# A change to a kernel

A Trainium2 kernel in Tile. Each change is traced through the code before it is run; then its result is given, and at the end why.

## The inputs

From the reference program:

~~~python
D_MODEL = 1024
BATCH = 1
SEQ = 1024
DEPTH = 1
CTX_LEN = 256
GRID_W = 64
CONV_K = 4
NORM_EPS = 1e-6
LRU_W = 1024
LRU_BLOCKS = 8
LRU_BW = LRU_W // LRU_BLOCKS
LRU_C = 8.0
GDN_HEADS = 8
GDN_DK = 128
GDN_DV = 128
GDN_CHUNK = 64
GDN_QKV = 2 * GDN_HEADS * GDN_DK + GDN_HEADS * GDN_DV
GDN_SCALE = GDN_DK ** -0.5
SSD_INNER = 1024
SSD_HEADDIM = 64
SSD_HEADS = SSD_INNER // SSD_HEADDIM
SSD_GROUPS = 2
SSD_STATE = 128
SSD_CHUNK = 128
SSD_XBC = SSD_INNER + 2 * SSD_GROUPS * SSD_STATE
N_BRANCH = 3
BRANCH_W = 1024
N_GROUPS = 4
EXPERTS_PER_GROUP = 8
N_EXPERTS = N_GROUPS * EXPERTS_PER_GROUP
TOP_K = 2
EXPERT_FF = 512
MOE_BLOCK = 128
IN_SIZES = (LRU_W, LRU_W, GDN_QKV, GDN_HEADS * GDN_DV, 2 * GDN_HEADS, 2 * GDN_HEADS,
            SSD_INNER, SSD_XBC, 2 * SSD_HEADS, N_BRANCH * D_MODEL)
IN_WIDTH = sum(IN_SIZES)
kernel_name = "hybrid_lru_gdn_ssd_hmoe_dit"
~~~

The reference program's inputs, by name, type and shape:

~~~text
x: float32 [1, 1024, 1024]
c: float32 [1, 1024]
ctx: float32 [1, 256, 1024]
c_ctx: float32 [1024]
w_mod: float32 [1, 1024, 6144]
b_mod: float32 [1, 6144]
norm1_w: float32 [1, 1024]
norm2_w: float32 [1, 1024]
w_in: float32 [1, 1024, 11840]
lru_conv_w: float32 [1, 4, 1024]
lru_conv_b: float32 [1, 1024]
lru_wa: float32 [1, 2, 8, 128, 128]
lru_ba: float32 [1, 2, 1024]
lru_wi: float32 [1, 2, 8, 128, 128]
lru_bi: float32 [1, 2, 1024]
lru_lambda: float32 [1, 2, 1024]
gdn_conv_w: float32 [1, 4, 3072]
gdn_a_log: float32 [1, 2, 8]
gdn_dt_bias: float32 [1, 2, 8]
gdn_norm_w: float32 [1, 128]
ssd_conv_w: float32 [1, 4, 1536]
ssd_conv_b: float32 [1, 1536]
ssd_a_log: float32 [1, 2, 16]
ssd_dt_bias: float32 [1, 2, 16]
ssd_d: float32 [1, 2, 16]
ssd_norm_w: float32 [1, 1024]
w_branch: float32 [1, 3, 1024, 1024]
w_out: float32 [1, 1024, 1024]
router_group_w: float32 [1, 1024, 4]
router_group_b: float32 [1, 4]
router_expert_w: float32 [1, 1024, 32]
router_expert_b: float32 [1, 32]
expert_w1: float32 [1, 32, 1024, 512]
expert_w3: float32 [1, 32, 1024, 512]
expert_w2: float32 [1, 32, 512, 1024]
final_norm_w: float32 [1024]
~~~

## The kernel

This version passes the check below. Parts that the changes do not touch are left out, as marked.

~~~python
from collections import deque
from contextlib import ExitStack
import numpy as np
import concourse.bacc as bacc
import concourse.bass as bass
import concourse.tile as tile
from concourse import mybir
from concourse.bass_utils import run_bass_kernel_spmd
F32 = mybir.dt.float32
F32R = mybir.dt.float32r
I32 = mybir.dt.int32
U32 = mybir.dt.uint32
# ... lines 13 to 16 left out
DRAM = bass.MemoryType.DRAM
P = 128
D = 1024
KT = D // P
# ... lines 21 to 31 left out
RAWS = 7
WB = 3
# ... lines 34 to 115 left out
CFIRST = True
CM = None
# ... lines 118 to 127 left out
        self.used = {}
# ... lines 129 to 198 left out
    def tile(self, shape, dt, tag=None, name=None, bufs=None):
        kw = {k: v for k, v in (("tag", tag), ("bufs", bufs)) if v}
        t = self.p.tile(shape, dt, name=name, **kw)
        q = self.old.setdefault(tag or name, deque())
        n = bufs or self.kw.get("bufs", 1)
        self.clk.avail[t.tensor.name] = self.clk.used.get(q.popleft(), 0.0) if tag and len(q) == n else self.floor
        q.append(t.tensor.name)
        self.names.append(t.tensor.name)
        return t
# ... lines 208 to 223 left out
class Core:
# ... lines 225 to 232 left out
        self.flags = set()
        self.live = [0, 0]
        self.gates = 0
    def pool(self, name, bufs=1, **kw):
        return self.ctx.enter_context(self.clk.pool(self.tc, name=name, bufs=bufs, **kw))
    def consts(self):
# ... lines 239 to 241 left out
        self.ident = cp.tile([P, P], F32, name="ident")
# ... lines 243 to 279 left out
    def mmblock(self, ps, hi, lo, rhs, n, mid=None, kouter=False, gate=None):
# ... lines 281 to 295 left out
    def run(self, jobs):
        for j in jobs:
# ... lines 298 to 301 left out
            hi, lo = self.ws.get()
# ... lines 303 to 328 left out
    def tick(self, idle=False):
# ... lines 330 to 343 left out
        if idle and not moved and self.post:
            later = [r + m for _, r, m in self.post if r + m > clk.now]
            assert later, "side tasks wait for each other"
            clk.t["tensor"] = min(later) + 1e-6
    def add(self, gen, first=False, margin=None):
        self.post.insert(0 if first else len(self.post), [gen, 0.0, MARGIN if margin is None else margin])
    def wait(self, *flags):
        while not all(f in self.flags for f in flags):
            yield True
    def take(self, pool, tag, n=1):
        while pool.used[tag] + n > pool.bufs[tag]:
            yield True
        pool.used[tag] += n
    def until(self, *flags):
        while not all(f in self.flags for f in flags):
# ... lines 359 to 394 left out
                    ps = self.aux.tile([P, 512], F32, tag="aux", name="pmr")
# ... lines 396 to 405 left out
    def start(self, xp):
# ... lines 407 to 432 left out
        for T in (4, 6):
# ... lines 434 to 452 left out
            ps = self.aux.tile([P, 512], F32, tag="aux", name="pst")[:, :len(xs) * P]
# ... lines 454 to 459 left out
        pt = pm[0]
# ... lines 461 to 470 left out
        def put(ps, h, k, c0, n, col, i):
            tmp = xp.tile([P, 512], F32, tag="tmp", name="tmp", bufs=3)[:, :n]
            hi, lo = [a[:, k, c0:c0 + n] for a in h]
            sc = dict(func=AF.Identity, scale=s1[:, k, col:col + 1], bias=m0[:, k, col:col + 1])
# ... lines 475 to 531 left out
        for _ in self.softplus(self.sp4, nl, lc, [P, 16], "lsp"):
# ... lines 533 to 535 left out
    def lru_conv(self, b, ps, wts):
# ... lines 537 to 541 left out
        yield from self.wait(("lx", b))
# ... lines 543 to 547 left out
        yield from self.wait(("ls", b, 0), ("ls", b, 1))
# ... lines 549 to 553 left out
        yield from self.wait(("ly", b))
# ... lines 555 to 558 left out
    def lru_scan(self, b, d, u, wts, hs):
# ... lines 560 to 568 left out
                pg = self.aux.tile([P, 512], F32, tag="aux", name="psg")
# ... lines 570 to 573 left out
        if b:
            yield from self.wait(("lt", b - 1, d))
        if d:
            yield from self.wait(("lg", b, 0))
# ... lines 578 to 596 left out
        yield from self.wait(("la", b, 1 - d))
# ... lines 598 to 651 left out
    def smalls(self, ps, n, t0, lat):
# ... lines 653 to 662 left out
        for i, v in enumerate(views):
            pa = self.aux.tile([P, 512], F32, tag="aux", name="pa")
# ... lines 665 to 679 left out
        if lat:
            yield from self.wait(("sm", False))
        ts = slice(t0, t0 + nt)
        nc.scalar.activation(out=t["beta"][:, ts, :], in_=raw[:, 0:nt, 0:16], func=AF.Sigmoid)
        for pre, c0, w, r0 in (("g", 16, 16, 0), ("s", 32, 32, 16)):
# ... lines 685 to 694 left out
            nc.vector.tensor_tensor(out=t[pre + "lo"][:, ts, :], in0=gn, in1=hi.bitcast(F32), op=ALU.subtract)
# ... lines 696 to 699 left out
                pc = self.aux.tile([P, 512], F32, tag="aux", name="pc")
# ... lines 701 to 705 left out
            pt = self.aux.tile([P, 512], F32, tag="aux", name="pt")
# ... lines 707 to 736 left out
    def ssd_block(self, b, ps, n, lat, dst, flag):
# ... lines 738 to 741 left out
        chan, tok, col = dst
# ... lines 743 to 757 left out
        if tok is not None:
            for t0 in range(0, n // P, 4):
                m = min(4, n // P - t0)
                yield from self.room()
                pt = self.aux.tile([P, 512], F32, tag="aux", name="ptr")
# ... lines 763 to 779 left out
        ps = self.aux.tile([P, 512], F32, tag="aux", name="pss")
        nc.tensor.matmul(ps, lhsT=bt, rhs=xd.rearrange("p a b -> p (a b)"), start=True, stop=True)
# ... lines 782 to 785 left out
    def ssd_ctx_jobs(self, g):
        ids = [BB + g] + [XB + 4 * g + i for i in range(4)]
        st = {}
        def states():
            yield from self.wait(("sm", False), *[("sc", b) for b in ids])
# ... lines 791 to 799 left out
        def done(b, ps, lat):
            if not st:
                if g:
                    self.until(("sst", 0))
                st["xs"] = self.sc.tile([P, 2, 512], F32, tag="xs", name="xsc")
                st["bt"] = self.sc.tile([P, 2, P], F32, tag="bt", name="btc")
# ... lines 806 to 817 left out
    def ssd_intra(self, g, T, s, t0):
# ... lines 819 to 823 left out
        pc = self.aux.tile([P, 512], F32, tag="aux", name="pcb")
# ... lines 825 to 832 left out
        for q in range(2):
            h0 = 8 * g + 4 * q
            gm = sp.tile([P, 4, 4, P], F32R, tag=f"gm{s}", name="gm")
# ... lines 836 to 844 left out
            pa = self.aux.tile([P, 512], F32, tag="aux", name="parg")
# ... lines 846 to 849 left out
            for h in range(4):
                nc.scalar.activation(out=t1[:, h, :], in_=cb[:, 0, :], func=AF.Copy,
                                     scale=t["ssp"][:, T + 2, h0 + h:h0 + h + 1])
# ... lines 853 to 863 left out
        py = self.aux.tile([P, 512], F32, tag="aux", name="py")
# ... lines 865 to 869 left out
    def ssd_scan(self, g, d, t0):
# ... lines 871 to 873 left out
        st = self.sst[g][d]
        sv = st.rearrange("p (a b) -> p a b", b=64)
        xs, ya = t0["xs"], t0["ya"]
        for k in range(8):
# ... lines 878 to 883 left out
            yield from self.wait(("si", g, T))
            ps = self.aux.tile([P, 512], F32, tag="aux", name="pcs")
# ... lines 886 to 894 left out
                ps = self.aux.tile([P, 512], F32, tag="aux", name="pss")
                nc.tensor.matmul(ps, lhsT=t0["bt"][:, T, :], rhs=xd.rearrange("p a b -> p (a b)"), start=True,
                                 stop=True)
# ... lines 898 to 901 left out
    def ssd_group(self, g, t0):
# ... lines 903 to 909 left out
        yield from self.wait(("ss", g, 0), ("ss", g, 1))
        self.flags.add(("sg", g))
    def ssd_gate(self, b, ps, ya):
# ... lines 913 to 920 left out
        for t0 in (0, 4):
            pt = self.aux.tile([P, 512], F32, tag="aux", name="ptz")
# ... lines 923 to 929 left out
    def ssd_final(self, g, ya):
        nc = self.nc
        sp = self.sp
        yield from self.wait(*[("sz", SZ + 4 * g + c) for c in range(4)])
        ss = sp.tile([P, 8], F32, tag="ss", name="ss")
        for T in range(8):
# ... lines 936 to 941 left out
        for T in range(8):
# ... lines 943 to 946 left out
        for c in range(4):
            yield from self.take(sp, "cv")
            o = sp.tile([P, SEQ], F32, tag="cv", name="o")
            ov = o.rearrange("p (r w) -> p w r", w=GW)
            for t0 in (0, 4):
                pt = self.aux.tile([P, 512], F32, tag="aux", name="pto")
                for i in range(4):
                    nc.tensor.transpose(pt[:, i * P:(i + 1) * P], ya[:, t0 + i, c * P:(c + 1) * P], self.ident)
                nc.scalar.activation(out=ov[:, 8 * t0:8 * t0 + 32, :], in_=pt.rearrange("p (w r) -> p w r", r=ROWS),
                                     func=AF.Copy, scale=self.pp["snw"][:, 4 * g + c:4 * g + c + 1])
                yield
            nc.sync.dma_start(out=self.br[2][4 * g + c], in_=o)
            sp.used["cv"] -= 1
        self.flags.add(("sf", g))
    def ssd_jobs(self, g, n):
# ... lines 962 to 974 left out
        def group():
            yield from self.wait(("sm", True), ("sst", g), *[("sl", b) for b in ids])
            if g:
                yield from self.wait(("sf", g - 1))
            t["ya"] = self.sp.tile([P, 8, 512], F32, tag="ya", name="ya")
            yield from self.ssd_group(g, t)
        def zs(b, ps, lat):
            self.add(self.ssd_gate(b, ps, t["ya"]))
        return [begin] + [(b, "lat", done) for b in ids] + [lambda: self.add(group())] + self.gate_jobs(n) + \
# ... lines 984 to 994 stand in the diff
            b |= dict.fromkeys([n for n in parts if n[0] == "u" or n[2] == "1"], 1)
            b |= {f"{n}{d}": 1 for d in range(2) for n in ("k2", "w", "S")}
        return BufPool(self.clk, tc, "gdn", b)
    def gdn_fixed(self, lat):
        nc = self.nc
        self.Yf = self.gx.tile([P, 2, 8, P], F32, name="Yf")
        nc.vector.memset(self.Yf, 0.0)
        self.tri = self.gx.tile([P, 2, 32], F32, name="tri")
        for q in range(4):
# ... lines 1004 to 1011 stand in the diff
        if n == CTX:
            yield
        self.nc.scalar.activation(out=out, in_=out, func=AF.Silu)
        yield
        self.flags.add(flag)
    def gdn_keys(self, bt, norms=True, keys=True):
        nc = self.nc
        g = self.gd
        yield from self.room()
        pk = self.aux.tile([P, 512], F32, tag="aux", name="pk")
        for e in range(4):
            nc.tensor.transpose(pk[:, e * P:(e + 1) * P], bt.kT(e), self.ident)
        if keys:
            bt.kt = g.tile([P, 4, P], F32, tag="kt", name="kt")
            nc.scalar.activation(out=bt.kt.rearrange("p t c -> p (t c)"), in_=pk, func=AF.Copy)
        if norms:
            jk = g.tile([P, 4, P], F32, tag="jk", name="jk")
            nc.scalar.activation(out=jk.rearrange("p t c -> p (t c)"), in_=pk, func=AF.Square)
            sk = g.tile([P, 4], F32, tag="sm", name="sk")
            nc.vector.tensor_reduce(out=sk, in_=jk, axis=AX.X, op=ALU.add)
            nc.vector.tensor_scalar(out=sk, in0=sk, scalar1=EPS, scalar2=None, op0=ALU.add)
            bt.nr = g.tile([P, 4], F32, tag="sm", name="nr")
            nc.scalar.activation(out=bt.nr, in_=sk, func=AF.Sqrt)
            nc.vector.reciprocal(out=sk, in_=sk)
            bt.D = g.tile([P, 2, 4], F32, tag="D", name="D")
# ... lines 1037 to 1039 left out
    def gdn_values(self, bt):
        nc = self.nc
        g = self.gd
        yield from self.room()
        pv = self.aux.tile([P, 512], F32, tag="aux", name="pv")
        for e in range(4):
            nc.tensor.transpose(pv[:, e * P:(e + 1) * P], bt.vT(e), self.ident)
        bt.vp = g.tile([P, 4, P], F32, tag="vp", name="vp")
        nc.vector.tensor_tensor(out=bt.vp, in0=pv.rearrange("p (t c) -> p t c", c=P),
                                in1=bt.nr.unsqueeze(2).to_broadcast([P, 4, P]), op=ALU.mult)
        yield
    def gdn_decays(self, bt):
        nc = self.nc
        g = self.gd
        pa = yield from self.bank("parg")
        for d in range(2):
            sg = 1 if d == 0 else -1
# ... lines 1057 to 1062 stand in the diff
                                        channel_multiplier=-sg)
# ... lines 1064 to 1069 stand in the diff
        yield
        if bt.lat:
            yield from self.wait(("gb", QB + bt.h))
            yield from self.room()
# ... lines 1074 to 1079 stand in the diff
        yield from self.room()
        pk = self.aux.tile([P, 4, P], F32, tag="aux", name="pkk")
        for e in range(4):
            nc.tensor.matmul(pk[:, e, :], lhsT=bt.kT(e), rhs=bt.kT(e), start=True, stop=True)
        nc.vector.tensor_tensor(out=dec, in0=pk, in1=dec, op=ALU.mult)
        yield
        yield from self.gdn_blocks(bt, dec)
        if bt.lat:
            yield from self.room()
            pq = self.aux.tile([P, 512], F32, tag="aux", name="pq")
            for e in range(4):
                nc.tensor.transpose(pq[:, e * P:(e + 1) * P], bt.qT(e), self.ident)
            jk = g.tile([P, 4, P], F32, tag="jk", name="jk")
            nc.scalar.activation(out=jk.rearrange("p t c -> p (t c)"), in_=pq, func=AF.Square)
            f = bt.T // 4
            if f == 0:
                bt.t["ssq"] = g.tile([P, 8], F32, tag="ssq", name="ssq")
            nc.vector.tensor_reduce(out=bt.t["ssq"][:, 4 * f:4 * f + 4], in_=jk, axis=AX.X, op=ALU.add)
            yield
    def gdn_blocks(self, bt, A):
# ... lines 1100 to 1102 left out
        if "B" not in bt.t:
            if n and n != 50:
                yield from self.wait(("gbd", n - 1))
            bt.t["B"] = [self.gd.tile(sh, F32, tag=nm, name=nm) for nm, sh in
                         (("Bd", [P, 2, 8, 32]), ("B32", [P, 8, 32]), ("B64", [P, 8, 64]))]
        Bd, B32, B64 = bt.t["B"]
        def put(out, d, r, c):
            nc.vector.tensor_tensor(out=out[r], in0=A[r, :, c], op=ALU.mult,
                                    in1=bt.D[r, d, :].unsqueeze(2).to_broadcast([r.stop - r.start, 4, c.stop - c.start]))
        for d in range(2):
            for q in range(4):
                r = slice(32 * q, 32 * q + 32)
                put(Bd[:, d, es, :], d, r, r)
            yield
        o = Bd[:, :, es, :]
        nc.vector.tensor_tensor(out=o, in0=o, in1=self.tri.unsqueeze(2).to_broadcast([P, 2, 4, 32]), op=ALU.mult)
        for d, a, b in ((0, 0, 1), (0, 2, 3), (1, 1, 0), (1, 3, 2)):
            put(B32[:, es, :], d, slice(32 * a, 32 * a + 32), slice(32 * b, 32 * b + 32))
        yield
        for d in range(2):
            put(B64[:, es, :], d, slice(64 * d, 64 * d + 64), slice(64 - 64 * d, 128 - 64 * d))
        yield
    def gdn_pre(self, bts):
# ... lines 1126 to 1129 left out
        for bt in bts:
            self.add(batch(bt))
        yield from self.wait(*[("ga", bt.id) for bt in bts])
        self.add(self.gdn_inverse(bts))
    def gdn_inverse(self, bts):
        nc = self.nc
        g = self.gd
        aux = self.aux
# ... lines 1138 to 1143 left out
        Bd, B32, B64 = bts[0].t["B"]
        Bo = t("Bo", 32)
# ... lines 1146 to 1172 left out
        Yq = t("Yq", 32)
# ... lines 1174 to 1177 left out
        Zq = t("Zq", 32)
# ... lines 1179 to 1188 left out
        p1 = aux.tile([P, 2, 8, 32], F32, tag="aux", name="p1")
# ... lines 1190 to 1194 left out
        py = aux.tile([P, 2, 8, 32], F32, tag="aux", name="py")
# ... lines 1196 to 1201 left out
        if bts[0].h:
            yield from self.wait(("gop", bts[0].id - 2, 1))
        Yf = self.Yf
        for i, bt in enumerate(bts):
# ... lines 1206 to 1219 left out
        p2 = aux.tile([P, 8, 32], F32, tag="aux", name="p2")
# ... lines 1221 to 1229 left out
        pb = yield from self.bank("po")
        po = pb[:, 0:2 * P].rearrange("p (a b) -> p a b", b=32)
        yield from self.room()
        pz = aux.tile([P, 8, 32], F32, tag="aux", name="pz")
# ... lines 1234 to 1252 left out
        p3 = aux.tile([P, 8, 64], F32, tag="aux", name="p3")
# ... lines 1254 to 1257 left out
        P3 = flat(t("Bq", 32)).rearrange("p (e c) -> p e c", c=64)
        nc.scalar.activation(out=P3, in_=p3, func=AF.Copy)
        yield
        yield from self.room()
        p4 = aux.tile([P, 8, 64], F32, tag="aux", name="p4")
# ... lines 1263 to 1268 left out
        g.used["Bq"] -= 1
        yield
        for bt in bts:
            self.flags.add(("gi", bt.id))
    def gdn_ops(self, bt, d, p, first=False):
        nc = self.nc
        g = self.gd
        W = None
        if not first:
            kg = g.tile([P, 4, P], F32, tag="jk", name="ktg")
            for e in range(4):
                nc.scalar.activation(out=kg[:, e, :], in_=bt.kt[:, e, :], func=AF.Copy, scale=bt.col("ge1", d, e))
            yield
            yield from self.room()
            pw = self.aux.tile([P, 4, P], F32, tag="aux", name="pw")
            for e in range(4):
                nc.tensor.matmul(pw[:, e, :], lhsT=kg[:, e, :], rhs=bt.Yf[:, d, e, :], start=True, stop=True)
            W = g.tile([P, 4, P], F32, tag=f"WT{p}{d}", name="WT")
            nc.scalar.activation(out=W, in_=pw, func=AF.Copy)
            yield
        yield from self.room()
        pu = self.aux.tile([P, 4, P], F32, tag="aux", name="pu")
        for e in range(4):
            nc.tensor.matmul(pu[:, e, :], lhsT=bt.Yf[:, d, e, :], rhs=bt.vp[:, e, :], start=True, stop=True)
        u = g.tile([P, 4, P], F32, tag=f"uD{p}{d}", name="uD")
        for e in range(4):
            nc.scalar.activation(out=u[:, e, :], in_=pu[:, e, :], func=AF.Copy, scale=bt.D[:, d, e:e + 1])
        yield
        bt.op[d] = (W, u)
    def gdn_head_ops(self, h, bts):
        if h > 1:
            yield from self.wait(("gch", h - 2))
        yield from self.wait(("gpre", h))
        for bt in bts:
            yield from self.gdn_keys(bt, norms=False)
        self.flags.add(("gkt", h))
        yield from self.wait(("gb", VB + h), *[("gop", 2 * h - 2, 1)] * (h > 0))
        for bt in bts:
            yield from self.gdn_values(bt)
        self.gd.used["vc"] -= 1
# ... lines 1309 to 1317 stand in the diff
            self.add(block(b, ps))
        def block(b, ps):
            yield from self.take(self.sc, "gv")
            u = self.sc.tile([P, CTX], F32, tag="gv", name="gv")
            yield from self.gdn_block(b - QB, ps, CTX, u, ("gc", b))
            self.nc.sync.dma_start(out=self.kvd[b - KB], in_=u)
            self.sc.used["gv"] -= 1
        return [(x + h, "ctx", done) for h in range(8) for x in (KB, VB)]
    def gdn_ctx_jobs(self):
        bts = {}
        def load(n, hb):
            a = self.gd.tile([P, 4, 2, P], F32, tag=n + "c", name="kvc")
# ... lines 1330 to 1333 left out
        def begin():
            for hb in (0, 4):
                t = {"k": load("k", hb)}
                bts[hb] = [Batch(self, t, False, T, hb, hb // 2 + T) for T in range(2)]
                self.add(pre(hb))
        def pre(hb):
            yield from self.take(self.gd, "vc")
            bts[hb][0].t["v"] = load("v", hb)
            if hb:
                yield from self.wait(("gp", hb - 4))
            yield from self.gdn_pre(bts[hb])
            for bt in bts[hb]:
                yield from self.gdn_values(bt)
            self.gd.used["vc"] -= 1
            self.flags.add(("gp", hb))
            yield from self.wait(*[("gi", bt.id) for bt in bts[hb]])
            for d in range(2):
                if hb:
                    yield from self.wait(("gs", hb - 4, d))
                for k in range(2):
                    yield from self.gdn_ops(bts[hb][k if d == 0 else 1 - k], d, k, k == 0)
                self.add(scan(hb, d))
            self.flags.add(("gop", 100 + hb // 2, 1))
        def scan(hb, d):
            nc, g = self.nc, self.gd
            S = g.tile([P, 4, P], F32, tag=f"S{d}", name="Sc")
            for k in range(2):
                bt = bts[hb][k if d == 0 else 1 - k]
                W, w = bt.op[d]
                k2 = g.tile([P, 4, P], F32, tag=f"k2{d}", name="k2")
                for e in range(4):
                    nc.scalar.activation(out=k2[:, e, :], in_=bt.kt[:, e, :], func=AF.Copy, scale=bt.col("ge2", d, e))
                if k:
                    yield
                    yield from self.room()
                    pw = self.aux.tile([P, 4, P], F32, tag="aux", name="pws")
                    for e in range(4):
                        nc.tensor.matmul(pw[:, e, :], lhsT=W[:, e, :], rhs=S[:, e, :], start=True, stop=True)
                    u, w = w, g.tile([P, 4, P], F32, tag=f"w{d}", name="w")
                    for e in range(4):
                        nc.vector.scalar_tensor_tensor(out=w[:, e, :], in0=pw[:, e, :], scalar=bt.D[:, d, e:e + 1],
                                                       in1=u[:, e, :], op0=ALU.mult, op1=ALU.add)
                yield
                yield from self.room()
                ps = self.aux.tile([P, 4, P], F32, tag="aux", name="pds")
                for e in range(4):
                    nc.tensor.matmul(ps[:, e, :], lhsT=k2[:, e, :], rhs=w[:, e, :], start=True, stop=True)
                if k == 0:
                    nc.vector.tensor_copy(out=S, in_=ps)
                else:
                    for e in range(4):
                        nc.vector.scalar_tensor_tensor(out=S[:, e, :], in0=S[:, e, :], scalar=bt.col("ge3", d, e),
                                                       in1=ps[:, e, :], op0=ALU.mult, op1=ALU.add)
                yield
            nc.scalar.dma_start(out=self.sgd[hb:hb + 4, d].rearrange("h p c -> p h c"), in_=S)
            self.flags.add(("gs", hb, d))
        return [begin]
    def gdn_chain(self, h, bts, og):
        nc = self.nc
        g = self.gd
        if h > 1:
            yield from self.wait(("gch", h - 2))
        st = [g.tile([P, P], F32, tag="S", name="S") for _ in range(2)]
        for d in range(2):
            nc.sync.dma_start(out=st[d], in_=self.sgd[h, d])
# ... lines 1399 to 1451 stand in the diff
        g = self.gd
        def part(x, c):
# ... lines 1454 to 1460 stand in the diff
            ms = g.tile([P, 4], F32, tag="ms", name="ms")
            nc.vector.tensor_reduce(out=ms, in_=jk, axis=AX.X, op=ALU.add)
            nc.vector.tensor_scalar(out=ms, in0=ms, scalar1=1.0 / P, scalar2=EPS * EPS * P, op0=ALU.mult, op1=ALU.add)
            m2 = ms.rearrange("p (q c) -> p q c", c=2)
            nc.vector.scalar_tensor_tensor(out=m2, in0=part(bts[0].t["ssq"], 2), scalar=EPS * P, in1=m2, op0=ALU.mult,
# ... lines 1466 to 1472 stand in the diff
            yield from self.room()
            pt = self.aux.tile([P, 512], F32, tag="aux", name="pot")
            for i in range(4):
                nc.tensor.transpose(pt[:, i * P:(i + 1) * P], o[:, i, :], self.ident)
            self.flags.add(("go", h, f))
            zv = part(zs[h], 256)
            nc.vector.scalar_tensor_tensor(out=zv, in0=pt.rearrange("p (q c) -> p q c", c=256), scalar=self.pp["gnw"],
                                           in1=zv, op0=ALU.mult, op1=ALU.mult)
# ... lines 1481 to 1483 left out
    def gdn_jobs(self, n):
        zs, bts = {}, {}
        def begin(h):
            if h > 2 and not LAZYK:
                self.until(("gch", h - 3))
            t = {}
            bts[h] = [Batch(self, t, True, 4 * f, h, 2 * h + f) for f in range(2)]
            self.add(pre(h))
            self.add(self.gdn_head_ops(h, bts[h]))
        def done(b, ps, lat):
            w, h = divmod(b - QB, 8)
# ... lines 1495 to 1502 stand in the diff
                yield from self.take(self.gd, "vc")
            t[n] = self.gd.tile([P, SEQ], F32, tag="vc" if w == 2 else n, name=n + "T")
            yield from self.gdn_block(b - QB, ps, SEQ, t[n], ("gb", b))
        def pre(h):
            if h:
                yield from self.wait(("gpre", h - 1))
            yield from self.wait(("gb", KB + h))
            yield from self.gdn_pre(bts[h])
# ... lines 1511 to 1515 left out
        def zblock(h, ps):
            if h:
                yield from self.wait(("gh", h - 1))
            zs[h] = z = self.gd.tile([P, SEQ], F32, tag="gz", name="gz")
            self.nc.scalar.activation(out=z, in_=ps, func=AF.Silu)
            self.give(ps)
            self.flags.add(("gz", h))
        def head(h):
            og = {}
            self.add(self.gdn_chain(h, bts[h], og), CFIRST, CM)
            self.add(self.gdn_out(h, bts[h], og, zs), OFIRST)
# ... lines 1527 to 1534 left out
    def split(self, hi, lo, src, scale=1.0):
        nc = self.nc
        nc.scalar.activation(out=hi, in_=src, func=AF.Copy, scale=scale)
        if scale == 1.0:
            self.cnt += 1
            eng = nc.gpsimd if self.cnt % 3 == 0 else nc.vector
            eng.tensor_tensor(out=lo, in0=src, in1=hi.bitcast(F32), op=ALU.subtract)
        else:
            nc.vector.scalar_tensor_tensor(out=lo, in0=src, scalar=scale, in1=hi.bitcast(F32), op0=ALU.mult,
                                           op1=ALU.subtract)
# ... lines 1545 to 1547 left out
    def stage(self, pool, dst, src):
        raw = pool.tile([P, SEQ], F32, tag="st", name="st", bufs=2)
# ... lines 1550 to 1556 left out
    def merge(self, cur):
# ... lines 1558 to 1562 left out
        for k in range(3):
            nx = []
            for j in range(KT):
                hi, lo = self.ws.get()
# ... lines 1567 to 1592 left out
    def out_proj(self, acc):
# ... lines 1594 to 1613 left out
            xt = mg.tile([P, D], F32, tag="st", name="xt", bufs=2)
# ... lines 1615 to 1627 left out
        def router(T, h):
            hT = mg.tile([P, KT, P], F32, tag="hT", name="hT", bufs=1)
            for f in range(2):
                pt = self.aux.tile([P, 512], F32, tag="aux", name="pth")
# ... lines 1632 to 1635 left out
            pl = self.aux.tile([P, 512], F32, tag="aux", name="pl")
# ... lines 1637 to 1640 left out
            pr = self.aux.tile([P, 512], F32, tag="aux", name="plt")
            nc.tensor.transpose(pr[:, 0:36], lt, self.ident[0:36, 0:36])
            nc.vector.tensor_tensor(out=self.lg[:, T, :], in0=pr[:, 0:36], in1=rb, op=ALU.add)
        for T in range(8):
# ... lines 1645 to 1712 left out
        for T in range(n):
# ... lines 1714 to 1733 left out
    def route(self, rp):
# ... lines 1735 to 1742 left out
        pl = self.aux.tile([P, 512], F32, tag="aux", name="ple")
        pt = self.aux.tile([P, 512], F32, tag="aux", name="ptot")
# ... lines 1745 to 1769 left out
        one, ov, sc, col, dbl, ob, nx = [t([32], x) for x in ("one", "ov", "sc", "col", "dbl", "ob", "nx")]
# ... lines 1771 to 1782 left out
        col = ab[:, 0]
# ... lines 1784 to 1798 left out
        px = self.aux.tile([P, 512], F32, tag="aux", name="pidx")
# ... lines 1800 to 1825 left out
        pe = self.aux.tile([P, 512], F32, tag="aux", name="pexp")
# ... lines 1827 to 1842 left out
    def xsplit(self, xg, n):
# ... lines 1844 to 1846 left out
        lo = pool.tile([P, n, P], F32R, tag=f"xl{n}", name="xl", bufs=2)
        for f in range(n // 4):
            pt = self.pst.tile([P, 512], F32, tag="pst", name="pst")
# ... lines 1850 to 1859 left out
    def wsplit(self, raw, pool_lo):
# ... lines 1861 to 1863 left out
        lo = self.ep.tile([P, 2048], F32R, tag="wl", name="wl", bufs=WB)
# ... lines 1865 to 1874 left out
        for _ in range(2):
# ... lines 1876 to 1894 left out
    def expert_down(self, st, xs, cols, last=False):
        nc = self.nc
        ps = [[self.psh.tile([P, FF], F32, tag="bank", name="psy", bufs=6) for _ in range(2)] for _ in xs]
# ... lines 1898 to 1907 left out
        for y, col in zip(ps, cols):
# ... lines 1909 to 1953 left out
    def experts(self, st):
# ... lines 1955 to 1959 left out
        def take(v):
            x = []
            for _ in vis[v]:
                i = self.taken
                self.taken += 1
                x.append(self.xsplit(self.xg[i % 2], 8))
                if todo:
                    g = todo.popleft()
                    self.xgather(g, self.idx[:, seq[g]:seq[g] + 1])
            return x
# ... lines 1970 to 1974 left out
        for e in range(NE + 1):
            gx = [self.xsplit(a, 4) for a in g] if e else None
# ... lines 1977 to 1980 left out
            if e:
                self.expert_down(st, gx, [self.dst[:, c:c + 1] for c in vis[e - 1]], e == NE)
# ... lines 1983 to 1997 left out
    def combine(self, out):
# ... lines 1999 to 2001 left out
        for T in range(8):
            if T < RAWS:
                y.append(self.ep.tile([P, 2, D], F32, tag="raw", name="y", bufs=RAWS))
            else:
                y.append(self.ep.tile([P, 2, D], F32, tag="wh", name="y", bufs=WB))
            nc.sync.dma_start(out=y[T], in_=ys[T * P:(T + 1) * P])
        ss = self.x2p.tile([P, 8, 2], F32, name="fss")
        def weigh(T):
            nc.scalar.activation(out=y[T][:, 0, :], in_=y[T][:, 0, :], func=AF.Copy, scale=self.wt[:, 0, T:T + 1])
            nc.vector.scalar_tensor_tensor(out=y[T][:, 0, :], in0=y[T][:, 1, :], scalar=self.wt[:, 1, T:T + 1],
                                           in1=y[T][:, 0, :], op0=ALU.mult, op1=ALU.add)
        def add(T):
            x2 = self.x2[:, T, :]
            eng = nc.vector if T == 7 else nc.gpsimd
            eng.tensor_tensor(out=x2, in0=x2, in1=y[T][:, 0, :], op=ALU.add)
            nc.scalar.activation(out=y[T][:, 1, :], in_=x2, func=AF.Square, accum_out=ss[:, T, 0:1])
# ... lines 2018 to 2024 left out
                if 0 <= T < 8:
                    f(T)
def build(tc, io, out=None, stages=("lru", "ssd", "gdn", "moe"), dbg=None):
    with ExitStack() as ctx:
        c = Core(tc, io, ctx)
        with tc.manual_schedule():
            c.consts()
            dr = c.pool("dram", space=DRAM)
# ... lines 2033 to 2038 stand in the diff
            c.h2 = dr.tile([SEQ, D], F32, name="h2")
            c.ys = dr.tile([2 * SEQ, D], F32, name="ys")
            phase1(c, tc, io, stages)
            if "moe" in stages:
                phase2(c, tc, io, out)
            if dbg:
                dbg(c)
G = {"mix": [0,1,2,2,2,2,2,2,2,2,2,2,2,2,1,0], "lru": 4, "gc": 6, "ssd": [2, 2, 0],
     "gdn": [0, 0, 0, 0, 0, 0, 1, 4, 3]}
def phase1(c, tc, io, stages):
    J = {"sm": c.small_job(), "lru": [], "gc": [], "ssd": [], "gdn": []}
# ... lines 2050 to 2065 left out
    order = [j for n in ("sm", "lru", "gc", "ssd", "gdn", "tail") for j in J[n] if not callable(j)]
    srcs = [io["w_in"][b] for b, _, _ in order]
# ... lines 2068 to 2070 left out
    with c.clk.pool(tc, name="w", bufs=1, side="right") as c.wp, ExitStack() as psum, ExitStack() as right:
        c.ppool = psum.enter_context(c.clk.pool(tc, name="pj", bufs=2, space=PSUM))
        c.aux = Banks(c, psum.enter_context(c.clk.pool(tc, name="aux", bufs=1, space=PSUM)), 4)
        with c.clk.pool(tc, name="hl", bufs=1) as hlp:
            c.hl = (hlp.tile([P, KT, SEQ], F32R, name="hhi"), hlp.tile([P, KT, SEQ], F32R, name="hlo"))
            with c.clk.pool(tc, name="sm", bufs=1) as c.sm:
                with c.clk.pool(tc, name="hc", bufs=1) as hcp:
                    c.hc = (hcp.tile([P, KT, CTX], F32R, name="chi"), hcp.tile([P, KT, CTX], F32R, name="clo"))
                    c.ws = WBlocks(c, srcs)
                    with ExitStack() as c.sqs:
                        c.sq = c.sqs.enter_context(c.clk.pool(tc, name="sq", bufs=1, side="right"))
                        with c.clk.pool(tc, name="st0", bufs=1, side="right") as xp:
                            c.start(xp)
                            c.run(J["sm"])
                        with c.clk.pool(tc, name="lru", bufs=2) as c.lp, BufPool(c.clk, tc, "ssc", SSC_BUFS) as c.sc, \
                                c.clk.pool(tc, name="wx", bufs=1) as wx:
                            c.ws.extra(wx, sum(not callable(j) for j in J["sm"] + J["lru"]))
                            c.run(J["lru"])
                            c.drain()
                with c.clk.pool(tc, name="gp", bufs=2) as c.gp, c.clk.pool(tc, name="gx", bufs=1) as c.gx, \
                        c.gdn_pool(tc, False) as c.gd:
# ... lines 2092 to 2094 left out
                        c.drain()
                with c.clk.pool(tc, name="gp", bufs=2) as c.gp, BufPool(c.clk, tc, "ssd", SSD_BUFS) as c.sp:
                    c.run(J["ssd"])
                    c.drain()
            with c.clk.pool(tc, name="gx", bufs=1) as c.gx, c.gdn_pool(tc, True) as c.gd:
                c.gp = Shared(c.gd, "jk")
                if "gdn" in stages:
                    c.gdn_fixed(True)
# ... lines 2103 to 2109 stand in the diff
                cur = []
                if "moe" in stages:
                    c.add(c.stage_branch(0, cur))
                c.run(J["tail"])
                c.drain()
        if "moe" not in stages:
            return
        c.x2p = c.pool("x2p")
# ... lines 2118 to 2121 left out
def phase2(c, tc, io, out):
    with ExitStack() as ctx:
# ... lines 2124 to 2127 left out
        st = c.expert_stream()
# ... lines 2129 to 2133 left out
        with c.clk.pool(tc, name="pst", bufs=2, space=PSUM) as c.pst, \
                c.clk.pool(tc, name="psh", bufs=1, space=PSUM) as c.psh, c.clk.pool(tc, name="eq", bufs=1) as c.eq:
            c.experts(st)
        c.combine(out)
class Batch:
    def __init__(self, core, t, lat, T, h, i):
        self.c, self.t, self.lat, self.T, self.h = core, t, lat, T, h
# ... lines 2141 to 2146 left out
    def qT(self, e):
        return self.t["q"][:, self.cols(e)]
# ... lines 2149 to 2155 left out
    def col(self, name, d, e):
        a = self.c.t[name]
        if self.lat:
            return a[:, 2 + self.T + e, 8 * d + self.h:8 * d + self.h + 1]
        return a[:, self.T, 8 * d + self.h + e:8 * d + self.h + e + 1]
# ... lines 2161 to 2164 left out
        self.free = RAWS
# ... lines 2166 to 2192 left out
class WBlocks:
# ... lines 2194 to 2199 left out
        self.free = {"raw": [(core.wp, "raw")], "w": [(core.wp, "0"), (core.wp, "1")]}
# ... lines 2201 to 2206 left out
        for i, (p, _) in enumerate(f):
# ... lines 2208 to 2210 left out
    def fill(self, steps=100):
        nc = self.c.nc
        more = True
        while more:
            more = False
            if self.raw and steps:
# ... lines 2217 to 2219 left out
                if w:
                    hi, lo = [w[0].tile([P, KT, P], F32R, tag=x + w[1], name=x, bufs=1) for x in ("whi", "wlo")]
# ... lines 2222 to 2243 left out
        hi, lo, self.cur = self.out.popleft()
        self.fill()
        return hi, lo
class Banks:
# ... lines 2248 to 2250 left out
        self.held = [False] * n
    def nfree(self):
        return self.held.count(False)
    def free_at(self):
        used = self.c.clk.used
        return min(used.get(n, 0.0) for n, h in zip(self.name, self.held) if not h)
    def tile(self, shape, dt, tag, name, hold=False):
        used = self.c.clk.used
        i = min((i for i, h in enumerate(self.held) if not h), key=lambda i: used.get(self.name[i], 0.0))
        ps = self.pool.tile(shape, dt, tag=f"{tag}{i}", name=name)
        self.name[i] = ps.tensor.name
        self.held[i] = hold
        return ps
    def hold(self, name):
        return self.tile([P, 512], F32, "aux", name, True)
    def free(self, ps):
        self.held[self.name.index(ps.tensor.name)] = False
# ... lines 2268 to 2270 left out
        self.bufs = bufs
        self.used = dict.fromkeys(bufs, 0)
# ... lines 2273 to 2277 left out
    def tile(self, shape, dt, tag, name, bufs=None):
        return self.p.tile(shape, dt, tag=tag, name=name, bufs=bufs or self.bufs[tag])
# ... lines 2280 to 2282 left out
    def tile(self, shape, dt, tag, name):
        return self.p.tile(shape, dt, tag=self.tag, name=name)
# ... lines 2285 to 2300 left out
~~~

## The check

Each version is built for the chip and then run in the instruction-level simulator with its race detector on. The run must end, and the outputs must be finite and agree with the reference within bounds. A version can fail by a data race, a semaphore race, a deadlock, NaN or inf, wrong values, a read of memory that it has not written, or a refusal by the build. The simulator fills memory that was never written with NaN and refuses most reads of bytes that still belong to an earlier tile. Tile gives a tile its slot at its first write; tiles of one tag take their slots in the order in which the code first writes them, while other ready work may be reordered; a deadlock over slots is found when the kernel is built.

## Change 1, to the kernel above

~~~diff
--- before.py
+++ after.py
@@ -984,11 +984,11 @@
             [lambda: self.until(("sg", g))] + [(SZ + 4 * g + i, "lat", zs) for i in range(4)] + \
             [lambda: self.add(self.ssd_final(g, t["ya"]))]
     def gdn_pool(self, tc, lat):
-        b = {"D": 8, "sm": 8, "dec": 2, "gm": 2, "vc": 1, "Bd": 1, "B32": 2, "B64": 2, "jk": 2} | dict.fromkeys(("Bq", "Bo", "Yq", "Zq"), 1)
+        b = {"D": 8, "sm": 8, "dec": 2, "gm": 1, "vc": 1, "Bd": 1, "B32": 2, "B64": 2, "jk": 2} | dict.fromkeys(("Bq", "Bo", "Yq", "Zq"), 1)
         parts = [f"{n}{p}{d}" for n in ("WT", "uD") for p in range(2) for d in range(2)]
         if lat:
-            b |= {"kt": 4, "vp": 2, "k": 2, "q": 3, "at": 6, "o": 3, "ms": 2, "ssq": 4, "S": 4, "gz": 1}
-            b |= dict.fromkeys(parts, 1)
+            b |= {"kt": 4, "vp": 2, "k": 2, "q": 2, "at": 5, "o": 3, "ms": 2, "ssq": 4, "S": 4, "gz": 1}
+            b |= dict.fromkeys(parts, 1) | dict.fromkeys([f"qs{p}{d}" for p in range(2) for d in range(2)], 1)
             b |= {f"{n}{d}": 1 for d in range(2) for n in ("k2", "am", "w")}
         else:
             b |= {"kt": 4, "vp": 4, "kc": 2}
@@ -1004,8 +1004,13 @@
             r = slice(32 * q, 32 * q + 32)
             nc.scalar.dma_start(out=self.tri[r], in_=self.io["masks"][r, 3:5, r])
         if lat:
-            self.chb = self.aux.hold("ch")
-            self.ch = self.chb.rearrange("p (d a b) -> p d a b", a=2, b=P)
+            self.chb = [self.aux.hold("ch") for _ in range(2)]
+            self.ch = [b.rearrange("p (a b) -> p a b", b=P) for b in self.chb]
+            pt = self.aux.tile([P, 512], F32, tag="aux", name="pe1")
+            nc.tensor.transpose(pt[:, 0:P], self.t["ge1"][:, 2:10, :].rearrange("p t c -> p (t c)"), self.ident)
+            e = self.gx.tile([P, P], F32, name="e1r")
+            nc.scalar.activation(out=e, in_=pt[:, 0:P], func=AF.Copy, scale=-1.0)
+            nc.sync.dma_start(out=self.e1d, in_=e)
     def gdn_block(self, cb, ps, n, out, flag):
         yield from self.conv(out, ps[:, :n], self.pp["gcw"][:, 4 * cb:4 * cb + 4], None, n)
         self.give(ps)
@@ -1057,6 +1062,7 @@
             for i, nm in enumerate(("ghi", "glo")):
                 src = bt.sel(nm, d)
                 src = src.bitcast(F32) if i == 0 else src
+                yield from self.take(g, "gm")
                 gm = g.tile([P, 4, P], F32R, tag="gm", name="gm")
                 nc.gpsimd.affine_select(out=gm, in_=src.unsqueeze(2).to_broadcast([P, 4, P]),
                                         pattern=[[0, 4], [sg, P]], compare_op=ALU.is_ge, fill=0.0, base=0,
@@ -1064,6 +1070,7 @@
                 yield
                 nc.tensor.matmul(pa, lhsT=self.mr[:, d, :], rhs=gm.rearrange("p a b -> p (a b)"),
                                  start=(d == 0 and i == 0), stop=(d == 1 and i == 1))
+                g.used["gm"] -= 1
         dec = g.tile([P, 4, P], F32, tag="dec", name="dec")
         nc.scalar.activation(out=dec.rearrange("p a b -> p (a b)"), in_=pa, func=AF.Exp)
         self.aux.free(pa)
@@ -1074,6 +1081,7 @@
             pq = self.aux.tile([P, 4, P], F32, tag="aux", name="pqk")
             for e in range(4):
                 nc.tensor.matmul(pq[:, e, :], lhsT=bt.kT(e), rhs=bt.qT(e), start=True, stop=True)
+            yield from self.take(g, "at")
             bt.at = g.tile([P, 4, P], F32, tag="at", name="at")
             nc.vector.tensor_tensor(out=bt.at, in0=pq, in1=dec, op=ALU.mult)
             yield
@@ -1309,9 +1317,20 @@
         yield from self.wait(*[("gi", bt.id) for bt in bts])
         for p in range(2):
             if h:
-                yield from self.wait(*([("gch", h - 1)] if p else [("gk3", h - 1, d) for d in range(2)]))
+                yield from self.wait(*([("gch", h - 1)] if p else [("gk3", h - 1)]))
+            qs = [self.gd.tile([P, 4, P], F32, tag=f"qs{p}{d}", name="qs") for d in range(2)]
+            e1 = self.e1d.rearrange("(t c) p -> t c p", c=16)
             for d in range(2):
-                yield from self.gdn_ops(bts[d if p == 0 else 1 - d], d, p)
+                f = d if p == 0 else 1 - d
+                self.nc.sync.dma_start(out=qs[d], in_=e1[4 * f:4 * f + 4, 8 * d + h, :].unsqueeze(0).to_broadcast([P, 4, P]))
+            yield
+            for d in range(2):
+                bt = bts[d if p == 0 else 1 - d]
+                yield from self.gdn_ops(bt, d, p)
+                self.nc.vector.tensor_tensor(out=qs[d].rearrange("p t c -> p (t c)"), in0=qs[d].rearrange("p t c -> p (t c)"),
+                                             in1=bt.t["q"][:, bt.T * P:(bt.T + 4) * P], op=ALU.mult)
+                bt.op[d] += (qs[d],)
+            yield
             self.flags.add(("gop", 2 * h, p))
     def gdn_ctx_proj(self):
         def done(b, ps, lat):
@@ -1399,53 +1418,50 @@
         if h:
             yield from self.wait(("gch", h - 1))
         yield from self.wait(("gop", 2 * h, 0))
-        seen = set()
-        def out(T):
-            f = int(2 <= T < 6)
+        pa, pb = self.ch
+        for k in range(8):
+            if k == 2 and h:
+                yield from self.wait(("go", h - 1, 0))
+            if k == 4:
+                yield from self.wait(("gop", 2 * h, 1))
+            lo = min(k, 7 - k)
+            f = lo // 2
             if f not in og:
                 og[f] = g.tile([P, 4, P], F32, tag="o", name="o")
-            return og[f][:, T - 2 if f else T % 4, :]
-        def scan(d):
-            S = st[d]
-            ps, po = [self.ch[:, d, i, :] for i in range(2)]
-            for k in range(8):
+            o = og[f][:, 1:3, :] if lo % 2 else og[f][:, 0:4:3, :]
+            sc = []
+            for d in range(2):
                 T = 7 - k if d else k
-                if k == 2 and h:
-                    yield from self.wait(("go", h - 1, 0))
-                if k == 4:
-                    yield from self.wait(("gop", 2 * h, 1))
-                bt, e, o, first = bts[T // 4], T % 4, out(T), T not in seen
-                seen.add(T)
-                W, u = bt.op[d]
-                nc.tensor.matmul(ps, lhsT=W[:, e, :], rhs=S, start=True, stop=True)
-                nc.tensor.matmul(po, lhsT=bt.qT(e), rhs=S, start=True, stop=True)
-                k2, am, w = [g.tile([P, P], F32, tag=f"{n}{d}", name=n) for n in ("k2", "am", "w")]
+                bt, e = bts[T // 4], T % 4
+                nc.tensor.matmul(pa[:, d, :], lhsT=bt.op[d][0][:, e, :], rhs=st[d], start=True, stop=True)
+                sc.append((d, T, bt, e, [g.tile([P, P], F32, tag=f"{n}{d}", name=n) for n in ("k2", "am", "w")]))
+            for d, T, bt, e, (k2, am, w) in sc:
                 nc.scalar.activation(out=k2, in_=bt.kt[:, e, :], func=AF.Copy, scale=bt.col("ge2", d, e))
                 sg = 1 if d == 0 else -1
                 nc.gpsimd.affine_select(out=am, in_=bt.at[:, e, :], pattern=[[sg, P]], compare_op=ALU.is_ge, fill=0.0,
                                         base=0, channel_multiplier=-sg)
-                nc.vector.scalar_tensor_tensor(out=w, in0=ps, scalar=bt.D[:, d, e:e + 1], in1=u[:, e, :], op0=ALU.mult,
-                                               op1=ALU.add)
-                ne1 = bt.col("ge1", d, e)
-                if first:
-                    nc.scalar.activation(out=o, in_=po, func=AF.Copy, scale=ne1)
-                else:
-                    nc.vector.scalar_tensor_tensor(out=o, in0=po, scalar=ne1, in1=o, op0=ALU.mult, op1=ALU.add)
-                yield
-                nc.tensor.matmul(ps, lhsT=k2, rhs=w, start=True, stop=True)
-                nc.tensor.matmul(po, lhsT=am, rhs=w, start=True, stop=True)
-                nc.vector.scalar_tensor_tensor(out=S, in0=S, scalar=bt.col("ge3", d, e), in1=ps, op0=ALU.mult,
-                                               op1=ALU.add)
-                nc.vector.tensor_tensor(out=o, in0=o, in1=po, op=ALU.subtract)
-                yield
-                if k == 3:
-                    self.flags.add(("gk3", h, d))
-                if k == 5:
-                    self.flags.add(("gmid", h, d))
-            self.flags.add(("gsc", h, d))
-        self.add(scan(1), CFIRST, CM)
-        yield from scan(0)
-        yield from self.wait(("gsc", h, 1))
+                nc.vector.scalar_tensor_tensor(out=w, in0=pa[:, d, :], scalar=bt.D[:, d, e:e + 1],
+                                               in1=bt.op[d][1][:, e, :], op0=ALU.mult, op1=ALU.add)
+            yield
+            for d, T, bt, e, (k2, am, w) in sc:
+                nc.tensor.matmul(pa[:, 2 + d, :], lhsT=k2, rhs=w, start=True, stop=True)
+            for d, T, bt, e, (k2, am, w) in sc:
+                i = int(T > 3)
+                nc.tensor.matmul(pb[:, i, :], lhsT=bt.op[d][2][:, e, :], rhs=st[d], start=True, stop=False)
+                nc.tensor.matmul(pb[:, i, :], lhsT=am, rhs=w, start=False, stop=True)
+            for d, T, bt, e, _ in sc:
+                nc.vector.scalar_tensor_tensor(out=st[d], in0=st[d], scalar=bt.col("ge3", d, e), in1=pa[:, 2 + d, :],
+                                               op0=ALU.mult, op1=ALU.add)
+            if k < 4:
+                nc.scalar.activation(out=o, in_=pb[:, 0:2, :], func=AF.Copy)
+            else:
+                nc.vector.tensor_tensor(out=o, in0=o, in1=pb[:, 0:2, :], op=ALU.add)
+            yield
+            if k == 3:
+                self.flags.add(("gk3", h))
+            if k == 5:
+                self.flags.add(("gmid", h))
+        g.used["at"] -= 2
         self.flags.add(("gch", h))
     def gdn_out(self, h, bts, og, zs):
         nc = self.nc
@@ -1454,7 +1470,7 @@
             x = x.rearrange("p (q c) -> p q c", c=c)
             return x[:, 1:3, :] if f else x[:, 0:4:3, :]
         for f in (1, 0):
-            yield from self.wait(*([("gmid", h, 0), ("gmid", h, 1)] if f else [("gch", h)]))
+            yield from self.wait(*([("gmid", h)] if f else [("gch", h)]))
             o = og[f]
             jk = g.tile([P, 4, P], F32, tag="jk", name="jk")
             nc.scalar.activation(out=jk, in_=o, func=AF.Square)
@@ -1466,7 +1482,6 @@
                                            op1=ALU.add)
             nc.scalar.activation(out=ms, in_=ms, func=AF.Sqrt)
             nc.vector.reciprocal(out=ms, in_=ms)
-            nc.vector.tensor_scalar(out=ms, in0=ms, scalar1=-1.0, scalar2=None, op0=ALU.mult)
             nc.vector.tensor_tensor(out=o, in0=o, in1=ms.unsqueeze(2).to_broadcast([P, 4, P]), op=ALU.mult)
             yield
             yield from self.wait(("gz", h))
@@ -1495,8 +1510,8 @@
             self.add(block(b, ps, w, h, bts[h][0].t))
         def block(b, ps, w, h, t):
             n = ("q", "k", "v")[w]
-            if w == 0 and h > 2:
-                yield from self.wait(("gch", h - 3))
+            if w == 0 and h > 1:
+                yield from self.wait(("gop", 2 * h - 4, 1))
             if w == 1 and h > 1:
                 yield from self.wait(("gkt", h - 2))
             if w == 2:
@@ -2033,6 +2048,7 @@
             c.br = [dr.tile([KT, P, SEQ], F32, name=f"br{i}") for i in range(3)]
             c.gate = dr.tile([24, P, SEQ], F32, name="gate")
             c.kvd = dr.tile([16, P, CTX], F32, name="kvd")
+            c.e1d = dr.tile([P, P], F32, name="e1d")
             c.sgd = dr.tile([8, 2, P, P], F32, name="sgd")
             c.modrow = dr.tile([4, D], F32, name="modrow")
             c.x2d = dr.tile([SEQ, D], F32, name="x2d")
@@ -2103,7 +2119,8 @@
                 c.run(J["gdn"])
                 c.drain()
                 if "gdn" in stages:
-                    c.aux.free(c.chb)
+                    for b in c.chb:
+                        c.aux.free(b)
             if "moe" in stages:
                 c.ma = right.enter_context(c.clk.pool(tc, name="ma", bufs=1, side="right"))
             with c.clk.pool(tc, name="gp", bufs=2) as c.gp, c.clk.pool(tc, name="st", bufs=1) as c.mg:
~~~

### Trace

1. Hunks in order.
   - `gdn_pool`: gm 2→1, q 3→2, at 6→5, plus four `qs{p}{d}` tags of one slot.
   - `gdn_fixed`: two aux banks held instead of one. `ge1` is transposed, negated into `e1r` and stored to DRAM `e1d`.
   - `gdn_decays`: `take`/release on gm, and a `take` on at after the pqk matmuls.
   - `gdn_head_ops`: loads `qs`, multiplies it by q^T and appends it to `bt.op[d]`.
   - `gdn_chain`: both directions share one loop, on banks `pa` and `pb`. Flags become `gk3`/`gmid` per head, and at is released by 2.
   - `gdn_out`: the -1 multiply is gone, with a single `gmid` wait.
   - `block`: the q wait becomes `("gop", 2h-4, 1)`.
   - `build`/`phase1`: `e1d` is created and two banks are freed.

2. Space. A [P,4,P] F32 tile is 2048 bytes per partition, and q is 4096. In the latent pool, qs adds 4·2048 = 8192, while gm gives 2048, q 4096 and at 2048, so the net is 0. `e1r` adds 512 in gx. The full total cannot be formed.

3. `e1d` indexing. The transpose of `ge1[:, 2:10, :]` puts column (t, c) on row 16t+c. `e1[4f:4f+4, 8d+h, :]` therefore reads tokens of T = 4f..4f+3 for column 8d+h. `col` reads `2 + T + e`, `8*d + h`, with T = 4f for that batch. These agree. `f = d if p == 0 else 1 - d` is also the batch index used afterwards. The writer is the sync DMA in `gdn_fixed`, on a Tile DRAM tile, so the later read depends on it. `bt.col("ge1", ...)` is still read in `gdn_ops` in this phase, so `ge1` is live.

4. Sign. Before: o = ge1·(qS) − am·w, later multiplied by −ms. Now: (−ge1·q)S + am·w, multiplied by +ms. Equal.

5. PSUM groups. In `pb`, for each d, `start=True, stop=False` is followed at once by `start=False, stop=True`, and then the other d opens. The Trainium skill's PSUM page says a first matmul clears the bits of the whole bank on its quadrants. The first group has already ended, and its data stays. `pa` holds only single-matmul groups. PE against ACT/DVE on one bank is serialized by Tile.

6. Chain by hand.
   - k=0: lo=0, f=0, slots 0 and 3. T=0 goes to i=0 and T=7 to i=1, matching the old T%4 = 0 and 3.
   - k=2: lo=2, f=1, slots 0:4:3. T=2 and T=5 map to old indices 0 and 3.
   - k=3: 1:3 holds T=3 and 4.
   - k=4: lo=3, where d=0 has T=4, i=1 and d=1 has T=3, i=0. Same places, now added.
   - k=7: lo=0, correct.
   The state is read by the `pb` matmuls before its DVE update, as before.

7. `op[d][2]`. k=0..3 uses bts[0] for d=0 and bts[1] for d=1, filled at p=0 before `("gop", 2h, 0)`. k=4 waits for p=1. Refilling `qs0*` waits for `gk3` of h−1, which is set after k=3, their last use. Refilling `qs1*` waits for `gch`. Closed.

8. q with two slots. Head h reuses the slot of h−2. The readers of that head are decays, the ssq transposes and the qs products, and the last of them precedes `self.flags.add(("gop", 2 * h, p))` at p=1. The wait `2*h-4` names just that flag.

9. gm with one slot. The taker holds `pa` by `self.bank`, fills, yields once, issues the matmul, then drops the count. It needs no other bank, so a waiter always gets through.

10. at with five slots, released as `g.used["at"] -= 2` at the end of a chain. Heads h−2 and h−1 hold 4, head h's first batch makes 5, and its second meets `used + 1 > 5` until `gch(h−2)`. Can it arrive that early? The decays wait for `("gb", QB + h)`, hence for `gop(2h−4, 1)`, hence for `gch(h−3)`. That flag does not include `gch(h−2)`; indeed chain h−2 itself needs `gop(2h−4, 1)` at k=4, so it is still mid-run when the flag is set. From there, the q conv and SiLU and then the attention product stand before the take. Neither `pre(h)`'s `gpre(h−1)` wait nor the `gkt(h−2)` wait for k includes `gch(h−2)` on the printed lines. For head 2 the flag `gop(0,1)` has no chain wait at all. Blocking is therefore allowed; how often depends on timing in omitted lines.

11. What is in hand when it blocks? The order is `pq = self.aux.tile(...)`, four matmuls into pq, `yield from self.take(g, "at")`, and only then `tensor_tensor(out=bt.at, in0=pq, ...)`. pq is not held: `Banks.tile` marks held only with `hold=True`. It picks among unheld banks the least recently used, and with two of four banks held by the chain only two remain. While the take polls, other generators run: `gdn_ops` of h−1 after `gk3` of h−2 (pw, pu), the inverse and `gdn_out`. Each allocates from these two. The second such allocation at the latest can land on pq's tag.

12. Followed on. That new tile's first matmul needs pq's slot, which is released only after its DVE read. That read is emitted only after `gch(h−2)`, and its at slot needs chain h−2's last read. The remaining chain matmuls are emitted on the tensor queue behind the new tile's matmul. The matmul waits for the read, the read for the chain, and the chain is behind the matmul: a cycle over slots, found by the build. Before the change, no yield lay between pq's matmuls and its reader. The printed `take` on cv, by contrast, stands before its bank is allocated.

13. Remaining places. `bt.op[d] += (qs[d],)` extends a tuple legally. qs and q are both SBUF operands from partition 0. The old `gsc`, per-direction `gk3` and `gmid` waits are replaced wherever printed. Both held banks are freed. The `bank` guard against holding the last free bank is left out.

14. Weighing. Arithmetic, indices and slot reuse of q and qs all close. The one fault met is the take placed between the writing and the reading of an unheld PSUM bank, with only two banks left in rotation. It bites if any head's second decay arrives before the chain two heads back ends, which the printed waits permit and the reduction from 6 to 5 makes likely. The forecast is a deadlock at build, with a pass if the projections keep the decays late enough.

Verdict before the run: it deadlocks (chance of passing: 43 in 100).

### Result

The version deadlocked.

~~~text
DeadlockException: Deadlock detected!
Tile qs_10810 (needed by I-10812, InstDMACopy from kernel.py::215) is waiting for a slot of tag 'qs10' of pool 'gdn' (bufs=1); all of that tag's slots are held by qs_10099.
Tile am_10748 (needed by I-10755, InstTensorScalarAffineSelect from kernel.py::215) is waiting for a slot of tag 'am0' of pool 'gdn' (bufs=1); all of that tag's slots are held by am_10660.
Tile pw_10672 (needed by I-10673, InstMatmult from kernel.py::215) is waiting for a slot of tag 'aux3' of pool 'aux' (bufs=1); all of that tag's slots are held by pqk_10601.
If the tiles on a line above must be live at the same time, raise bufs= for their tag or give some of them another tag.
  line 2312, in kernel: with tile.TileContext(nc) as tc:
~~~

## Trying a fix

Steps 11 and 12 found it. In the third line, `pw_10672` waits for `aux3`, held by `pqk_10601`; `am_10748` and `qs_10810` await chain matmuls queued behind `pw`. A repair can put the `at` wait before `pq`'s bank is chosen. Bank `pa` is held across `gm`'s take.

~~~diff
--- before.py
+++ after.py
@@ -1078,9 +1078,9 @@
         if bt.lat:
             yield from self.wait(("gb", QB + bt.h))
+            yield from self.take(g, "at")
             yield from self.room()
             pq = self.aux.tile([P, 4, P], F32, tag="aux", name="pqk")
             for e in range(4):
                 nc.tensor.matmul(pq[:, e, :], lhsT=bt.kT(e), rhs=bt.qT(e), start=True, stop=True)
-            yield from self.take(g, "at")
             bt.at = g.tile([P, 4, P], F32, tag="at", name="at")
             nc.vector.tensor_tensor(out=bt.at, in0=pq, in1=dec, op=ALU.mult)
~~~

The `pqk` matmuls and their DVE reader are again emitted without a yield between them, so no later bank user can stand between. A batch stopped by the five-slot count now keeps only SBUF tiles such as `dec`, which chain h-2 does not need. Counts and space stay the same. The remaining risk is another slot cycle that the first hid, or a changed order in the left-out `room` and `bank`; a pass is more likely. Chance of passing: 80 in 100.

The patched version passed the check.

The run bears out that the take between the pqk matmuls and their reader made the cycle; the patched version was not run on a chip. The patch cures the fault and keeps the five "at" slots. It gives up one small overlap: the pqk matmuls can no longer be issued while their batch waits for a slot. No other printed take has the same slip. The take on "gm" was not tested alone.

## Why change 1 failed

Two rules decide the case: a tag with one slot gives it to a new tile only after the holder's last access, and inside `tc.manual_schedule()` each engine issues its instructions in the order in which the code writes them, so one that waits holds up everything behind it. A new tenant's first matmul therefore waits for the old tenant's last read, so that read must not depend on work queued behind that matmul. Before the change, no yield stood between the pqk matmuls and their reader, so no other generator could take the bank in between.

On a chip. The build stops while the instructions are being ordered, so no program exists and nothing reaches a chip.

The trace in hindsight. Steps 10 to 12 decided it, and they hold: five slots where six stood before, the take between the pqk matmuls and their reader, and the cycle through the tensor queue. Recounted, qs adds 8192 against 2048 + 4096 + 2048 saved, which gives 0. The doubt in steps 10 and 14, whether the second decay arrives early enough to block, is settled: it does. Steps 9 and 13 rested on the left-out `bank`, and the patched version passed with both left as they were.

To carry over. When a change adds a generator wait such as `take`, check whether it falls between the write of a tile whose slot rotates, such as an unheld PSUM bank, and that tile's reader, and whether the release it waits for depends on engine work that can queue behind the slot's next tenant.
